# A change to a kernel

A Trainium2 kernel in raw Bass. Each change is traced through the code before it is run; then its result is given, and at the end why.

## The inputs

From the reference program:

~~~python
D_MODEL = 1024
BATCH = 1
SEQ = 256
DEPTH = 2
CTX_LEN = 256
GRID_W = 64
EPS = 1e-6
N_MOD = 6
HEAD_DIM = 64
ATTN_WIDTH = D_MODEL // 2
N_HEADS = ATTN_WIDTH // HEAD_DIM
N_KV_HEADS = 2
Q_PER_KV = N_HEADS // N_KV_HEADS
ROPE_THETA = 10000.0
ATTN_BLOCK = 128
SSD_WIDTH = D_MODEL - ATTN_WIDTH
SSD_HEAD_DIM = 64
SSD_HEADS = SSD_WIDTH // SSD_HEAD_DIM
SSD_GROUPS = 2
HEADS_PER_GROUP = SSD_HEADS // SSD_GROUPS
D_STATE = 128
CONV_WIDTH = 5
SSD_CHUNK = 128
D_FF = -(-8 * D_MODEL // (3 * 256)) * 256
Q_DIM = N_HEADS * HEAD_DIM
KV_DIM = N_KV_HEADS * HEAD_DIM
BC_DIM = SSD_GROUPS * D_STATE
XBC_DIM = SSD_WIDTH + 2 * BC_DIM
IN_DIM = Q_DIM + 2 * KV_DIM + SSD_WIDTH + XBC_DIM + SSD_HEADS
IN_SPLITS = (Q_DIM, Q_DIM + KV_DIM, Q_DIM + 2 * KV_DIM, Q_DIM + 2 * KV_DIM + SSD_WIDTH,
             Q_DIM + 2 * KV_DIM + SSD_WIDTH + XBC_DIM)
N_HEADS_2 = D_MODEL // HEAD_DIM
N_KV_HEADS_2 = 4
GROUP = N_HEADS_2 // N_KV_HEADS_2
RMS_EPS = 1e-6
NEG_INF = -1e30
def setup_inputs(seed=0):
    out = dict(first_inputs(seed))
    for name, value in second_inputs(seed + 1).items():
        if name != "x":
            out[name + "_2"] = value
    return out
def setup_inputs(seed=0):
    import zlib
    import numpy as np
    out = dict(_drawn_inputs(seed))
    spreads = {}
    factors = {'q_norm': 8.0,
     'k_norm': 8.0,
     'conv_b': 3.399,
     'd_skip': 2.742,
     'attn_gain_2': 3.714,
     'b_ada_2': 3.697,
     'kv_gain_2': 8.0,
     'b_kv_ada_2': 8.0,
     'cmp_pe_k_2': 5.642}
    for name, (base, spread) in spreads.items():
        noise = np.random.default_rng([zlib.crc32(name.encode()), seed]).standard_normal(out[name].shape)
        drawn = base * np.exp(spread * noise) if base else spread * noise
        out[name] = jnp.asarray(drawn.astype(out[name].dtype))
    for name, factor in factors.items():
        out[name] = (out[name] * factor).astype(out[name].dtype)
    return out
~~~

## The kernel

This version passes the check below. Parts that the changes do not touch are left out, as marked.

~~~python
import math
import numpy as np
import concourse.bass as bass
from concourse import mybir
F32 = mybir.dt.float32
I32 = mybir.dt.int32
U32 = mybir.dt.uint32
F32R = mybir.dt.float32r
ALU = mybir.AluOpType
ACT = mybir.ActivationFunctionType
AX = mybir.AxisListType.X
P = 128
D = 1024
KD = D // P
T = 256
NT = T // P
EPS = 1e-6
NEG = -1e30
TAKEN = -3e38
HD = 64
LAT, CTX = 0, 1
# ... lines 22 to 30 left out
ROPE_THETA = 10000.0
IDX_SCALE = 8 ** -0.5 * 64 ** -0.5
class Engine:
    def __init__(self, nc, engine, name):
        self.e, self.sem, self.n, self.met = engine, nc.alloc_semaphore(name), 0, {}
    def now(self):
        return (self.sem, self.n)
    def wait(self, *marks):
        for sem, value in marks:
            if value > self.met.get(sem.name, 0):
                self.e.wait_ge(sem, value)
                self.met[sem.name] = value
    def op(self, f, *a, after=(), **k):
        self.wait(*after, self.now())
        return self.free(f, *a, **k)
    def put(self, f, *a, after=(), **k):
        self.wait(*after)
        return self.free(f, *a, **k)
    def free(self, f, *a, **k):
        f(*a, **k).then_inc(self.sem, 1)
        self.n += 1
        return self.now()
class Slot:
    def __init__(self, nc, name, ap):
        self.ap, self.sem, self.n, self.reader = ap, nc.alloc_semaphore(name), 0, None
def bc(ap, axis, n):
    shape = list(ap.shape)
    return ap.unsqueeze(axis).broadcast_to(shape[:axis] + [n] + shape[axis:])
def constants():
    p = np.arange(P)
# ... lines 61 to 67 stand in the diff
    cos, sin = np.cos(ang.astype(np.float64)), np.sin(ang.astype(np.float64))
    tab = np.stack([np.concatenate([cos, cos], 1), np.concatenate([-sin, sin], 1)], 1)
    c["axial"] = tab.reshape(NT, P, 2, HD).transpose(1, 0, 2, 3).astype(np.float32)
    inv = np.float32(1.0) / (np.float32(ROPE_THETA) ** (np.arange(0, HD, 2, dtype=np.float32) / np.float32(HD)))
    c["inv"] = np.broadcast_to(inv.astype(np.float32), (P, 32)).copy()
    key = np.arange(T)
    tok = (np.arange(NT)[None, :] * P + p[:, None])
    c["causal"] = np.where(key[None, None, :] <= tok[:, :, None], 0.0, NEG).astype(np.float32)
    end = np.arange(NCMP) * CMPS + CMPL - 1
# ... lines 77 to 83 stand in the diff
    pe = Engine(nc, nc.tensor, "s_pe")
    ve = Engine(nc, nc.vector, "s_ve")
    ac = Engine(nc, nc.scalar, "s_ac")
    po = Engine(nc, nc.gpsimd, "s_po")
    v, a, t = nc.vector, nc.scalar, nc.tensor
    def sb(name, shape, dt=F32):
        return nc.alloc_sbuf_tensor(name, shape, dt)
    views = {}
    def sb_r(name, shape):
        buf = sb(name, shape)
        start = nc.sbuf_base - 4 * int(np.prod(shape[1:]))
        views[buf.name] = nc.alloc_sbuf_tensor_at(name + "_r", shape, F32R, offset=start)
        return buf
# ... lines 97 to 104 stand in the diff
    wide = sb_r("wide", [P, 5216])
    XT = sb_r("XT", [P, KD, T])
# ... lines 107 to 109 left out
    prow = sb("prow", [P, 2, D])
    grow = sb("grow", [P, 2, D])
# ... lines 112 to 114 left out
    psum = nc.alloc_psum_tensor("psum", [P, 8, 512], F32)
    bank_free = [[] for _ in range(8)]
    ccol = sb("ccol", [P, 3, KD])
    s_cond = nc.alloc_semaphore("s_cond")
# ... lines 119 to 127 stand in the diff
    const = {}
    s_par, s_late = nc.alloc_semaphore("s_par"), nc.alloc_semaphore("s_late")
    par, late = [0], [0]
    def param(dst, src):
        nc.scalar.dma_start(dst, src).then_inc(s_par, 16)
        par[0] += 16
# ... lines 134 to 188 stand in the diff
        marks = [e.now() for e in (pe, ve, ac)]
        for e in (pe, ve, ac):
            e.wait(*marks)
    def bank_for_pe(b):
        pe.wait(*bank_free[b])
        return psum[:, b, :]
    def read_by(b, *marks):
        bank_free[b] = list(marks)
    def load_rows(*pairs):
        ac.wait(ve.now(), ac.now())
        for dst, src in pairs:
            nc.scalar.dma_start(dst, src).then_inc(s_row, 16)
            rows[0] += 16
# ... lines 202 to 205 left out
    def fetch(slot, *pairs):
        if slot.reader:
            sp.wait(slot.reader)
        for dst, src in pairs:
# ... lines 210 to 229 stand in the diff
            slot = d_slots[ring["d"] % 2]
            ring["d"] += 1
        slot_at[n] = slot
# ... lines 233 to 290 stand in the diff
        return at_step[0]
    def fill(n):
        credit[0] = min(credit[0] + 0.5 * n, 8.0)
        while credit[0] >= 1:
# ... lines 295 to 373 stand in the diff
            grow_n[u] += 16
            asked.append(((job, s, blk), u))
    asked = []
    def take_gate():
        _, u = asked[0]
        return grow[:, u, :], (s_grow[u], grow_n[u])
    def gate_read():
        _, u = asked.pop(0)
# ... lines 382 to 386 left out
        ac.op(a.activation, dst, m_, ACT.Sqrt, after=[ve.now()])
        ve.op(v.reciprocal, dst, dst, after=[ac.now()])
# ... lines 389 to 394 left out
        part = (slice(4 * half, 4 * half + 4), slice(tt * P, (tt + 1) * P))
        hi, lo = px_hi[:, part[0], part[1]], XT[:, part[0], part[1]]
        ac.op(a.activation, one_pass(hi), src, ACT.Copy, after=[pe.now(), ve.now()])
        ve.op(low, lo, src, hi, after=[ac.now()])
    def normed_T(s, which, split=False):
        for tt in range(NT):
# ... lines 401 to 405 left out
            for half in range(2):
                bk = bank_for_pe(half)
                pe.wait(ac.now())
                for k in range(4):
                    pe.free(t.transpose, bk[:, k * P:(k + 1) * P], xn[:, 4 * half + k:D:KD], ident[:])
# ... lines 411 to 417 stand in the diff
                    split_x(tt, half, XT[:, 4 * half:4 * half + 4, tt * P:(tt + 1) * P])
# ... lines 419 to 429 left out
        hi, lo, w_hi, w_lo = (one_pass(z) for z in (hi, lo, w_hi, w_lo))
        t.matmul(out_, hi, w_hi, start=start, stop=False)
        t.matmul(out_, hi, w_lo, start=False, stop=False)
# ... lines 433 to 439 left out
    def begin_product(w, c0, c1):
        tiles = [(c, min(512, c1 - c)) for c in range(c0, c1, 512)]
        wv = w.rearrange("(p k) n -> p k n", k=KD)
        read = [None] * 2
        def next_tile(j):
# ... lines 445 to 450 left out
            for half, s in enumerate((slot, late)):
                ks = slice(4 * half, 4 * half + 4)
                nc.sync.dma_start(tile[:, ks, :], wv[:, ks, c:c + n]).then_inc(s.sem, 16)
# ... lines 454 to 456 left out
            for half, s in enumerate((slot, late)):
                lo = tile[:, 4 * half:4 * half + 4, :]
                his.append(spare[2 * u + half][:, 0:4 * n].rearrange("p (k n) -> p k n", k=4))
                ac.op(a.activation, one_pass(his[half]), lo, ACT.Copy, after=[(s.sem, s.n), *free])
# ... lines 461 to 469 left out
        x_split = ve.now()
# ... lines 471 to 698 left out
        exp_of, pv_of, turned, copied, outs = {}, {}, {}, {}, {}
# ... lines 700 to 764 left out
        buf = nc.alloc_sbuf_tensor_at(name, [P, n], F32, offset=pool0 + 4 * start)
        views[buf.name] = nc.alloc_sbuf_tensor_at(name + "_r", [P, n], F32R, offset=pool0 + 4 * start)
        return buf
    def meet4():
        marks = [e.now() for e in (pe, ve, ac, po)]
        for e in (pe, ve, ac, po):
            e.wait(*marks)
    def x_tile(t4):
        return x[:, CTX if t4 < 2 else LAT, t4 % 2, :]
    TB = 4
    xhi = at("xhi", 0, 4096)[:].rearrange("p (k q) -> p k q", k=KD)
    xlo = at("xlo", 4096, 4096)[:].rearrange("p (k q) -> p k q", k=KD)
    whi = [at(f"whi{u}", 8192 + 4096 * u, 4096) for u in range(2)]
    xnb = at("xnb", 12288, 2048)[:].rearrange("p (a n) -> p a n", a=2)
# ... lines 779 to 791 left out
    few = at("few", 30304, 128)[:]
# ... lines 793 to 805 left out
    def rstd_in(dst, m_, n):
        ve.op(v.tensor_scalar, m_, dst, 1.0 / n, EPS, ALU.mult, ALU.add, after=[ac.now()])
        ac.op(a.activation, dst, m_, ACT.Sqrt, after=[ve.now()])
        ve.op(v.reciprocal, dst, dst, after=[ac.now()])
        ve.op(v.tensor_tensor, m_, m_, dst, ALU.mult)
        ve.op(v.tensor_tensor, m_, m_, dst, ALU.mult)
        ve.op(v.tensor_scalar, m_, m_, -0.5, 1.5, ALU.mult, ALU.add)
        return ve.op(v.tensor_tensor, dst, dst, m_, ALU.mult)
    def joint_norm():
        ss = st[:, 0:4]
        for t4 in range(TB):
            ac.op(a.activation, xnb[:, t4 % 2], x_tile(t4), ACT.Square, accum_out=ss[:, t4:t4 + 1])
        known = rstd_in(ss, st[:, 4:8], D)
        turned, late = {}, None
        def remainder(part, rounded):
            ve.put(low, xlo[part], xlo[part], xhi[part], after=[rounded])
        for t4 in range(TB):
# ... lines 823 to 826 left out
            for half in range(2):
                b = 2 * (t4 % 2) + half
                bk = bank_for_pe(b)
                pe.wait(scaled)
                for k in range(4):
# ... lines 832 to 839 stand in the diff
                if late:
# ... lines 841 to 847 stand in the diff
        spans = [(XBC0, 512), (XBC0 + 512, 512), (Q0, 512), (K0, 256), (Z0, 512)]
        KV = 3
        tile_of, landed, split_of, slot_of_tile = {}, {}, {}, {}
        def fetch_tile(j):
            c, n = spans[j]
            width = 264 if j == KV else n
            slot = w_slot()
            late = w_late[w_slots.index(slot)]
            tile = slot.ap[:, 0:KD * width].rearrange("p (k n) -> p k n", k=KD)
            if slot.reader:
                sp.wait(slot.reader)
            for half, s in enumerate((slot, late)):
                ks = slice(4 * half, 4 * half + 4)
                nc.sync.dma_start(tile[:, ks, 0:n], w[:, ks, c:c + n]).then_inc(s.sem, 16)
                s.n += 16
                if j == KV:
                    nc.sync.dma_start(tile[:, ks, 256:264], w[:, ks, DT0:IN1]).then_inc(s.sem, 16)
                    s.n += 16
            tile_of[j], slot_of_tile[j], landed[j] = tile, slot, [(slot.sem, slot.n), (late.sem, late.n)]
        def hi_of_tile(j):
            width = 264 if j == KV else spans[j][1]
            return whi[j % 2][:, 0:KD * width].rearrange("p (k n) -> p k n", k=KD)
        def split_tile(j):
            split_of[j] = []
            hi, tile = hi_of_tile(j), tile_of[j]
            for half in range(2):
                ks = slice(4 * half, 4 * half + 4)
                rounded = ac.put(a.activation, one_pass(hi[:, ks]), tile[:, ks], ACT.Copy, after=[landed[j][half]])
                if j == 0:
                    split_of[j].append(po.put(nc.gpsimd.tensor_tensor, one_pass(tile[:, ks]), tile[:, ks],
# ... lines 878 to 883 stand in the diff
            acc = cacc[:, blk % 2, s0:2]
            ve.put(v.tensor_scalar, acc, xbcT[:, blk, s0:2, 0:T], convp[:, l, blk, 0:1], None, ALU.mult,
                   after=[evac[blk]] + ([silu_of[blk - 2]] if blk >= 2 else []))
            for j in range(1, 5):
                ve.op(v.scalar_tensor_tensor, acc, xbcT[:, blk, s0:2, j:j + T], convp[:, l, blk, j:j + 1], acc,
                      ALU.mult, ALU.add)
            silu_of[blk] = ac.put(a.activation, xbcT[:, blk, s0:2, 2:258], acc, ACT.Silu, bias=convp[:, l, blk, 5:6],
                                  after=[ve.now()])
        def turn_x(t4):
            s, c0 = t4 // 2, 2 + (t4 % 2) * P
            bk = bank_for_pe(4)
            pe.wait(silu_of[3])
# ... lines 896 to 898 left out
        def turn_b(s):
            bk = bank_for_pe(5)
            pe.wait(silu_of[5])
# ... lines 902 to 910 left out
        def norm_q():
            ac.wait(*[qs[p_] for p_ in range(first, TB)])
# ... lines 913 to 964 left out
        def sink(j, p_, b, n, done):
# ... lines 966 to 978 left out
            else:
                read_by(b, ac.put(a.activation, zs[:, p_, :], src, ACT.Silu, after=[done, qs["reduced"]]))
# ... lines 981 to 986 stand in the diff
                if p_ == 1:
                    split_tile(2)
                conv(4 + p_)
            elif j == 2:
                if p_ == 2:
                    split_tile(3)
                    turn_x(0)
                    turn_x(1)
# ... lines 995 to 997 left out
            elif j == KV:
# ... lines 999 to 1001 left out
                    norm_q()
# ... lines 1003 to 1008 stand in the diff
                    norm_k()
                if p_ == first + 1:
# ... lines 1011 to 1023 stand in the diff
            hi, tile = hi_of_tile(j), tile_of[j]
            for p_ in range(first if j in (2, 4) else 0, TB):
                b = nb % 4
                nb += 1
# ... lines 1028 to 1035 stand in the diff
                                       k == 0, k == KD - 1)
# ... lines 1037 to 1051 left out
        for t4 in range(first, TB):
# ... lines 1053 to 1061 left out
    def attend(first, cat4):
        units = [(t4, h0, T) for t4 in range(first, 2) for h0 in (0, 4)]
        units += [(t4, h0, 2 * T) for t4 in (2, 3) for h0 in (0, 2, 4, 6)]
        exp_of, turned, copied, pv_of, outs = {}, {}, {}, {}, {}
        def scores(u):
            t4, h0, nk = units[u]
            nj, g, buf = 512 // nk, h0 // 4, u % 2
            pe.wait(*bank_free[0], *bank_free[1])
# ... lines 1070 to 1135 left out
        flat = dts.rearrange("p n d t h -> p n (d t h)")
        acum, tot, ea, cd, dte, wde = (dts[:, n] for n in (0, 1, 2, 3, 4, 7))
        bk = bank_for_pe(6)
        for d in range(2):
            pe.free(t.matmul, bk[:, 32 * d:32 * d + 32], tri[:, d, :], flat[:, 6, 32 * d:32 * d + 32], start=True, stop=True)
        summed = pe.free(t.matmul, bk[:, 64:128], ones[:], flat[:, 6, :], start=True, stop=True)
# ... lines 1142 to 1144 left out
        ac.put(a.activation, dte, dte, ACT.Exp, after=[ve.now()])
# ... lines 1146 to 1165 left out
        for n, (d, t4) in enumerate(chain):
# ... lines 1167 to 1185 left out
        for t4 in range(first, TB):
# ... lines 1187 to 1246 left out
        for t4 in range(first, TB):
# ... lines 1248 to 1252 left out
        first = 0 if l == 0 else 2
# ... lines 1254 to 1269 left out
        slot = w_slot()
        late = w_late[w_slots.index(slot)]
# ... lines 1272 to 1274 left out
        for half, s in enumerate((slot, late)):
# ... lines 1276 to 1279 left out
    def joint_out(l, cat4, keep, fetched):
        first = 0 if l == 0 else 2
# ... lines 1282 to 1285 left out
        his, split_of = [whi[u][:].rearrange("p (k n) -> p k n", k=KD) for u in range(2)], {}
        tiles = {0: fetched}
        def split_tile(j):
            slot, tile, landed = tiles[j]
            split_of[j] = []
            for half in range(2):
                ks = slice(4 * half, 4 * half + 4)
                rounded = ac.put(a.activation, one_pass(his[j][:, ks]), tile[:, ks], ACT.Copy, after=[landed[half]])
                if j == 0:
                    split_of[j].append(po.put(nc.gpsimd.tensor_tensor, one_pass(tile[:, ks]), tile[:, ks],
                                              one_pass(his[j][:, ks]), ALU.subtract, after=[rounded]))
                else:
                    split_of[j].append(ve.put(low, tile[:, ks], tile[:, ks], his[j][:, ks], after=[rounded]))
        split_tile(0)
        for t4 in range(first, TB):
# ... lines 1301 to 1311 left out
        x_split = ve.now()
# ... lines 1313 to 1319 left out
        nb, out_of, where = 0, {}, {}
        for j in range(2):
            slot, tile, landed = tiles[j]
            for t4 in range(first, TB):
# ... lines 1324 to 1327 left out
                for k in range(KD):
                    if k % 4 == 0:
                        pe.wait(split_of[j][k // 4], x_split)
# ... lines 1331 to 1338 left out
                if j == 1:
# ... lines 1340 to 1344 left out
                    known = rstd_in(ss, st[:, 8 + t4:9 + t4], D)
# ... lines 1346 to 1349 left out
            slot.reader = pe.now()
# ... lines 1351 to 1367 stand in the diff
            add_normed(s, 1)
    meet4()
    off = [0]
# ... lines 1371 to 1377 stand in the diff
    proj2 = wide[:, 0:NT * IN2].rearrange("p (t n) -> p t n", t=NT)
# ... lines 1379 to 1388 left out
    normed_T(LAT, 0, split=True)
# ... lines 1390 to 1418 left out
        for _ in range(TOPK // 8):
# ... lines 1420 to 1429 left out
    add_gated(acc_tile)
# ... lines 1431 to 1438 stand in the diff
    spare[0:2] = [arena[:, 0:2048], arena[:, 2048:4096]]
    spare[2] = arena[:, 6144:8192]
    kv = wide[:, 0:NT * 1536].rearrange("p (t n) -> p t n", t=NT)
# ... lines 1442 to 1456 left out
    normed_T(LAT, 2, split=True)
# ... lines 1458 to 1480 left out
        slot = w_slot()
        tile = slot.ap[:].rearrange("p (c n) -> p c n", c=16)
        pe.wait(fetch(slot, (tile, i["cmp_w1_%s_2" % "kv"[n]].rearrange("(c p) n -> p c n", p=P))))
        bk = bank_for_pe(3)
# ... lines 1485 to 1488 left out
        slot.reader = pe.now()
        ac.op(a.activation, hid[0:60], bk[0:60, 0:256], ACT.Gelu_apprx_tanh, after=[pe.now()])
        read_by(3, ac.now())
        bk = bank_for_pe(2)
# ... lines 1493 to 1497 left out
        bk = bank_for_pe(3)
# ... lines 1499 to 1511 left out
    normed_T(LAT, 0, split=True)
# ... lines 1513 to 1517 left out
    ve.op(v.tensor_scalar, gcf, gcf, 1.0, None, ALU.add, after=[ac.now()])
    ve.op(v.reciprocal, gcf, gcf)
    for tt in range(NT):
        bk = bank_for_pe(0)
# ... lines 1522 to 1526 left out
        ve.op(v.tensor_scalar, pc, s3, 0.125, None, ALU.mult, after=[pe.now()])
# ... lines 1528 to 1531 left out
        ac.op(a.activation, pc, pc, ACT.Exp, after=[ve.now()])
# ... lines 1533 to 1581 left out
        for half in range(2):
# ... lines 1583 to 1617 left out
        bk = bank_for_pe(4)
# ... lines 1619 to 1638 left out
    bk = bank_for_pe(4)
# ... lines 1640 to 1653 left out
        for half in range(2):
# ... lines 1655 to 2101 left out
        ss = st[:, tt:tt + 1]
# ... lines 2103 to 2117 left out
def kernel(**inputs):
# ... lines 2119 to 2123 left out
    arrays, args = {}, {}
    for name in NAMES:
        a = _np.ascontiguousarray(inputs[name])
        arrays["in_" + name] = a
        args[name] = nc.dram_tensor("in_" + name, a.shape, _mybir.dt.from_np(a.dtype), kind="ExternalInput").ap()
# ... lines 2129 to 2132 left out
~~~

## The check

Each version is built for the chip and then run in the instruction-level simulator with its race detector on. The run must end, and the outputs must be finite and agree with the reference within bounds. A version can fail by a data race, a semaphore race, a deadlock, NaN or inf, wrong values, a read of memory that it has not written, or a refusal by the build. The simulator fills memory that was never written with NaN and refuses most reads of bytes that still belong to an earlier tile.

## Change 1, to the kernel above

~~~diff
--- before.py
+++ after.py
@@ -61,7 +61,6 @@
     tri = (p[:, None] <= p[None, :]).astype(np.float32)
     c = {"ident": np.eye(P, dtype=np.float32), "ones": np.ones((P, P), np.float32)}
     c["tri"] = np.stack([tri, tri.T], 1)
-    c["trineg"] = np.where(c["tri"] > 0, 0.0, NEG).astype(np.float32)
     pos = np.arange(T)
     fr = (np.float32(ROPE_THETA) ** (-np.arange(16, dtype=np.float32) / np.float32(16))).astype(np.float32)
     ang = np.concatenate([(pos // 64).astype(np.float32)[:, None] * fr, (pos % 64).astype(np.float32)[:, None] * fr], 1)
@@ -77,7 +76,8 @@
     ok = end[None, None, :] <= tok[:, :, None]
     c["cmpmask"] = np.stack([np.where(ok, 0.0, NEG), ok], 2).astype(np.float32)
     c["iota"] = np.broadcast_to(np.arange(P, dtype=np.float32), (P, P)).copy()
-    c["row"] = (p[:, None] % 32 == np.arange(4)[None, :]).astype(np.float32)
+    at_row = np.array([32 * g + r for g in range(4) for r in range(2)] + [32 * g + 2 for g in range(4)])
+    c["sel"] = (p[:, None] == at_row[None, :]).astype(np.float32)
     return c
 def build(nc, i, out):
     sp = Engine(nc, nc.sync, "s_sp")
@@ -97,8 +97,7 @@
     def one_pass(ap):
         return bass.AP(tensor=views[ap.tensor.name], offset=ap.offset, ap=ap.ap)
     x = sb("x", [P, 2, NT, D])
-    stage = sb("stage", [2, 2 * 512])
-    parts4 = sb("parts4", [P, 512])
+    stage = sb("stage", [P, 2, 512])
     pool0 = nc.sbuf_base
     arena = sb_r("arena", [P, 11904])
     work = sb_r("work", [P, 3072])
@@ -119,9 +118,10 @@
     for n, name in enumerate(["c", "c_ctx", "c_2"]):
         src = i[name] if name == "c_ctx" else i[name][0]
         nc.scalar.dma_start(ccol[:, n, :], src.rearrange("(p k) -> p k", k=KD)).then_inc(s_cond, 16)
-    row = sb("c_row", [P, 4])
-    nc.scalar.dma_start(row[:], nc.inline_tensor(constants()["row"], name="k_row").ap()).then_inc(s_cond, 16)
+    sel = sb("c_sel", [P, 12])
+    nc.scalar.dma_start(sel[:], nc.inline_tensor(constants()["sel"], name="k_sel").ap()).then_inc(s_cond, 16)
     cs = sb("cs", [P, KD, 32])
+    staged = ve.op(v.memset, stage[:], 0.0)
     ac.wait(ve.op(v.memset, cs[:], 0.0))
     conditioned = ac.op(a.activation, cs[:].rearrange("p k c -> p c k")[:, 0:3, :], ccol[:], ACT.Silu,
                         after=[(s_cond, 64)])
@@ -134,55 +134,58 @@
     def late_param(dst, src):
         nc.gpsimd.dma_start(dst, src).then_inc(s_late, 16)
         late[0] += 16
-    posi = sb("posi", [P, NT], I32)
-    with nc.allow_non_contiguous_dma(reason="256 positions"):
-        param(posi[:], i["positions_2"][0].rearrange("(t p) -> p t", p=P))
-    for name, arr in constants().items():
-        if name == "row":
-            continue
-        flat = arr.reshape(arr.shape[0], -1)
-        buf = sb("c_" + name, list(flat.shape))
-        const[name] = buf
-        (param if name in ("ident", "inv") else late_param)(buf[:], nc.inline_tensor(flat, name="k_" + name).ap())
+    for s, name in ((CTX, "ctx"), (LAT, "x")):
+        param(x[:, s], i[name][0].rearrange("(t p) d -> p t d", p=P))
+    arrays = constants()
+    for name in arrays:
+        if name != "sel":
+            const[name] = sb("c_" + name, list(arrays[name].reshape(P, -1).shape))
+    param(const["ident"][:], nc.inline_tensor(arrays["ident"], name="k_ident").ap())
     ident, ones = const["ident"], const["ones"]
     tri = const["tri"][:].rearrange("p (d i) -> p d i", d=2)
-    trineg = const["trineg"][:].rearrange("p (d i) -> p d i", d=2)
     axial = const["axial"][:].rearrange("p (t c h) -> p t c h", t=NT, c=2)
     causal = const["causal"][:].rearrange("p (t k) -> p t k", t=NT)
     cmpmask = const["cmpmask"][:].rearrange("p (t c n) -> p t c n", t=NT, c=2)
-    for s, name in ((CTX, "ctx"), (LAT, "x")):
-        param(x[:, s], i[name][0].rearrange("(t p) d -> p t d", p=P))
     gcol = sb("gcol", [P, 9, KD])
     gains = [("norm_mix_pre", 0), ("norm_mix_pre", 1), ("norm_ffn_pre", 0), ("norm_ffn_pre", 1),
              ("attn_gain_2", 0), ("attn_gain_2", 1), ("ffn_gain_2", 0), ("ffn_gain_2", 1), ("kv_gain_2", None)]
     for n, (name, l) in enumerate(gains):
         src = i[name] if l is None else i[name][l]
         param(gcol[:, n, :], src.rearrange("(p k) -> p k", k=KD))
+    posi = sb("posi", [P, NT], I32)
     qkn = sb("qkn", [P, 2, 2, HD])
     dtp = sb("dtp", [P, 2, 3, 2, 8])
     ssdn = sb("ssdn", [P, 512])
-    tapsb = work[:, 1024:3072].rearrange("p (l n) -> p l n", l=2)
-    for l in range(2):
-        param(tapsb[0:5, l, :], i["conv_w"][l])
-        param(tapsb[5:6, l, :], i["conv_b"][l:l + 1])
-        late_param(qkn[:, l, 0, :], i["q_norm"][l].partition_broadcast(P))
-        late_param(qkn[:, l, 1, :], i["k_norm"][l].partition_broadcast(P))
-        for d, way in enumerate(("fwd", "bwd")):
-            late_param(dtp[:, l, 0, d, :], i["dt_bias_" + way][l].partition_broadcast(P))
-            late_param(dtp[:, l, 1, d, :], i["a_log_" + way][l].partition_broadcast(P))
-        late_param(dtp[:, l, 2, 0, :], i["d_skip"][l].partition_broadcast(P))
     wr = sb("wr", [P, KD, NEXP])
-    late_param(wr[:], i["moe_w_router_2"][0].rearrange("(p k) e -> p k e", k=KD))
     w2 = sb("w2", [P, 2, 2, HD])
     pe16 = sb("pe16", [16, 2, P])
-    for n, kv in enumerate("kv"):
-        late_param(w2[:, n], i[f"cmp_w2_{kv}_2"].rearrange("(c p) d -> p c d", p=P))
-        param(pe16[:, n, :], i[f"cmp_pe_{kv}_2"].rearrange("(c a) d -> c (a d)", a=2))
     convp = sb("convp", [P, 2, KD, 6])
-    col = sb("col", [P, 2, 3, 2, KD])
     st = sb("st", [P, 64])
     rope2 = sb("rope2", [P, NT, 2, HD])
-    params, lates = (s_par, par[0]), (s_late, late[0])
+    pe2 = sb("pe2", [P, 2, 16])
+    tapsb = prow
+    def ask_late_params():
+        for l in range(2):
+            late_param(tapsb[0:5, l, :], i["conv_w"][l])
+            late_param(tapsb[5:6, l, :], i["conv_b"][l:l + 1])
+        for l in range(2):
+            late_param(qkn[:, l, 0, :], i["q_norm"][l].partition_broadcast(P))
+            late_param(qkn[:, l, 1, :], i["k_norm"][l].partition_broadcast(P))
+            for d, way in enumerate(("fwd", "bwd")):
+                late_param(dtp[:, l, 0, d, :], i["dt_bias_" + way][l].partition_broadcast(P))
+                late_param(dtp[:, l, 1, d, :], i["a_log_" + way][l].partition_broadcast(P))
+            late_param(dtp[:, l, 2, 0, :], i["d_skip"][l].partition_broadcast(P))
+        for name in arrays:
+            if name not in ("sel", "ident"):
+                late_param(const[name][:], nc.inline_tensor(arrays[name].reshape(P, -1), name="k_" + name).ap())
+        with nc.allow_non_contiguous_dma(reason="256 positions"):
+            late_param(posi[:], i["positions_2"][0].rearrange("(t p) -> p t", p=P))
+        late_param(wr[:], i["moe_w_router_2"][0].rearrange("(p k) e -> p k e", k=KD))
+        for n, kv in enumerate("kv"):
+            late_param(w2[:, n], i[f"cmp_w2_{kv}_2"].rearrange("(c p) d -> p c d", p=P))
+            late_param(pe16[:, n, :], i[f"cmp_pe_{kv}_2"].rearrange("(c a) d -> c (a d)", a=2))
+        return (s_late, late[0])
+    params = (s_par, par[0])
     s_row = nc.alloc_semaphore("s_row")
     rows = [0]
     def meet():
@@ -210,20 +213,24 @@
             nc.sync.dma_start(dst, src).then_inc(slot.sem, 16)
             slot.n += 16
         return (slot.sem, slot.n)
-    NSTAGE = 2
-    s_bias = [nc.alloc_semaphore(f"s_bias{u}") for u in range(NSTAGE)]
-    s_kept = [nc.alloc_semaphore(f"s_kept{u}") for u in range(NSTAGE)]
-    kept_n, bias_n = [0] * NSTAGE, [0] * NSTAGE
-    jobs = [("mod0", i["w_mod"][0], i["b_mod"][0], 12, 0, 2), ("mod1", i["w_mod"][1], i["b_mod"][1], 12, 0, 2),
-            ("ada0", i["w_ada_2"][0], i["b_ada_2"][0], 12, 2, 1),
-            ("kv", i["w_kv_ada_2"], i["b_kv_ada_2"], 4, 2, 1), ("ada1", i["w_ada_2"][1], i["b_ada_2"][1], 12, 2, 1)]
-    row_of = {j[0]: nc.dram_tensor("rows_" + j[0], (j[5], j[3] * 512), F32).ap() for j in jobs}
-    ended = {}
+    s_bias = [nc.alloc_semaphore(f"s_bias{u}") for u in range(2)]
+    s_kept = [nc.alloc_semaphore(f"s_kept{u}") for u in range(2)]
+    kept_n, bias_n, turned_out = [0, 0], [0, 0], [staged, staged]
+    jobs = [("mod0", i["w_mod"][0], i["b_mod"][0], 3, 0, 2, (0, 2)), ("mod1", i["w_mod"][1], i["b_mod"][1], 3, 0, 2, (1, 3)),
+            ("ada0", i["w_ada_2"][0], i["b_ada_2"][0], 3, 2, 1, (4, 6)),
+            ("kv", i["w_kv_ada_2"], i["b_kv_ada_2"], 1, 2, 1, (8,)),
+            ("ada1", i["w_ada_2"][1], i["b_ada_2"][1], 3, 2, 1, (5, 7))]
+    row_of, col_of = {}, {}
+    for (name, w, b, nt, first, m, gs) in jobs:
+        col_of[name] = sb("col_" + name, [P, len(gs), m, 2, KD])
+        if nt == 3:
+            row_of[name] = nc.dram_tensor("rows_" + name, (m, 6 * D), F32).ap()
+    stored, known_cols = {}, {}
     mod_tiles = [(job, j) for job in jobs for j in range(job[3])]
-    slot_at, ahead, allow_ahead = {}, [0], [True]
-    FIRST = 8
+    slot_at, ahead, allow_ahead, last_half = {}, [0], [True], [None]
+    FIRST, MB = 8, 7
     def fetch_half(n):
-        (name, w, b, nt, first, m), j = mod_tiles[n // 2]
+        (name, w, b, nt, first, m, gs), j = mod_tiles[n // KD]
         if n < FIRST and n % 4 >= 2:
             slot = w_slots[n % 2]
         else:
@@ -233,58 +240,85 @@
         if slot.reader:
             sp.wait(slot.reader)
         wv = w.rearrange("(p k) n -> p k n", k=KD)
-        nc.sync.dma_start(slot.ap[:, 0:2048].rearrange("p (k n) -> p k n", k=4),
-                          wv[:, 4 * (n % 2):4 * (n % 2) + 4, j * 512:(j + 1) * 512]).then_inc(slot.sem, 16)
+        nc.sync.dma_start(slot.ap[:, 0:2048], wv[:, n % KD, j * 2048:(j + 1) * 2048]).then_inc(slot.sem, 16)
         slot.n += 16
     def look_ahead(n):
-        while ahead[0] <= min(n, 2 * len(mod_tiles) - 1):
+        while ahead[0] <= min(n, KD * len(mod_tiles) - 1):
             fetch_half(ahead[0])
             ahead[0] += 1
     def load_bias(q):
         if q < len(mod_tiles):
-            (name, w, b, nt, first, m), j = mod_tiles[q]
-            u = q % NSTAGE
-            po.wait((s_kept[u], kept_n[u]))
-            nc.gpsimd.dma_start(stage[0:m, u * 512:(u + 1) * 512], b[j * 512:(j + 1) * 512].partition_broadcast(m)).then_inc(
-                s_bias[u], 16)
-            bias_n[u] += 16
-    def store_rows(q, summed):
-        (name, w, b, nt, first, m), j = mod_tiles[q]
-        u = q % NSTAGE
-        po.wait(summed)
-        nc.gpsimd.dma_start(row_of[name][0:m, j * 512:(j + 1) * 512], stage[0:m, u * 512:(u + 1) * 512]).then_inc(s_kept[u], 16)
-        kept_n[u] += 16
-        ended[name, j] = [(s_kept[x_], kept_n[x_]) for x_ in range(NSTAGE)]
+            (name, w, b, nt, first, m, gs), j = mod_tiles[q]
+            u = q % 2
+            po.wait((s_kept[u], kept_n[u]), turned_out[u])
+            for g in range(4):
+                c0 = (4 * j + g) * 512
+                nc.gpsimd.dma_start(stage[32 * g + first:32 * g + first + m, u, :], b[c0:c0 + 512].partition_broadcast(m)).then_inc(
+                    s_bias[u], 16)
+            bias_n[u] += 64
+    def store_gates(q, summed):
+        (name, w, b, nt, first, m, gs), j = mod_tiles[q]
+        u = q % 2
+        if nt == 3 and j > 0:
+            po.wait(summed)
+            for g in ((0, 1) if j == 1 else (2, 3)):
+                c0 = (4 * j + g) * 512
+                nc.gpsimd.dma_start(row_of[name][0:m, c0:c0 + 512], stage[32 * g + first:32 * g + first + m, u, :]).then_inc(
+                    s_kept[u], 16)
+            kept_n[u] += 32
+            stored[name, j] = (s_kept[u], kept_n[u])
     def modulations():
         load_bias(0)
-        for q, ((name, w, b, nt, first, m), j) in enumerate(mod_tiles):
-            u = q % NSTAGE
-            rows_ = stage[0:m, u * 512:(u + 1) * 512]
-            bank = 6 + q % 2 if 2 * q < FIRST else 7
-            for half in range(2):
-                n = 2 * q + half
+        fresh = True
+        for q, ((name, w, b, nt, first, m, gs), j) in enumerate(mod_tiles):
+            u = q % 2
+            if q > 0:
+                load_bias(q)
+            for k in range(KD):
+                n = KD * q + k
                 look_ahead(n if not allow_ahead[0] else max(min(n + 3, FIRST - 1), n + 1))
                 slot = slot_at.pop(n)
                 pe.wait((slot.sem, slot.n))
-                if half == 0:
-                    pe.wait(*bank_free[bank])
-                for k in range(4):
-                    mm = t.matmul(psum[32 * k:32 * k + 32, bank, :], cs[:, 4 * half + k, :], slot.ap[:, k * 512:(k + 1) * 512],
-                                  start=(half == 0), stop=(half == 1), tile_position=(0, 32 * k))
+                if fresh:
+                    pe.wait(*bank_free[MB])
+                ends = k == KD - 1 or n == last_half[0]
+                for g in range(4):
+                    mm = t.matmul(psum[32 * g:32 * g + 32, MB, :], cs[:, k, :], slot.ap[:, g * 512:(g + 1) * 512],
+                                  start=fresh, stop=ends, tile_position=(0, 32 * g))
                 mm.then_inc(pe.sem, 1)
                 pe.n += 1
                 slot.reader = pe.now()
-                if half == 1:
-                    parted = ve.op(v.tensor_copy, parts4[:], psum[:, bank, :], after=[pe.now()])
+                fresh = ends
+                if ends:
+                    summed = ve.op(v.tensor_tensor, stage[:, u], stage[:, u], psum[:, MB, :], ALU.add,
+                                   after=[pe.now(), (s_bias[u], bias_n[u])])
+                    read_by(MB, summed)
                 yield ("half", n)
-            load_bias(q + 1)
-            pe.wait(parted)
-            pe.free(t.matmul, psum[0:m, bank, :], row[:, first:first + m], parts4[:], start=True, stop=True)
-            summed = ve.op(v.tensor_tensor, rows_, rows_, psum[0:m, bank, :], ALU.add, after=[pe.now(), (s_bias[u], bias_n[u])])
-            read_by(bank, summed)
-            store_rows(q, summed)
+            store_gates(q, summed)
+            pe.wait(summed)
+            nw = 4 * m
+            for k in range(KD):
+                for half in range(2):
+                    turned = pe.free(t.matmul, psum[HD * half:HD * half + HD, MB, k * nw:(k + 1) * nw], stage[:, u, k:512:KD],
+                                     sel[:, 0:8] if m == 2 else sel[:, 8:12], start=True, stop=True, tile_position=(0, HD * half))
+            turned_out[u] = turned
+            cols = psum[:, MB, 0:KD * nw].rearrange("p (k g s) -> p g s k", k=KD, g=4)
+            for c, pair, which in {0: ((1, 0, 0), (0, 1, 0)), 1: ((1, 1, 1),), 2: ((0, 0, 1),)}[j]:
+                for half in range(2):
+                    part = slice(HD * half, HD * half + HD)
+                    dst, src = col_of[name][part, which, :, c, :], cols[part, 2 * pair + half]
+                    if c == 0:
+                        ve.put(v.scalar_tensor_tensor, dst, src, 1.0, bc(gcol[part, gs[which], :], 1, m), ALU.add, ALU.mult,
+                               after=[turned, params])
+                    else:
+                        ve.put(v.tensor_copy, dst, src, after=[turned])
+            known_cols[name, j] = ve.now()
+            read_by(MB, ve.now())
             yield ("tile", q)
     progress = modulations()
+    pe.wait(conditioned)
+    next(progress)
+    lates = ask_late_params()
     at_step, credit = [None], [0.0]
     def mod_step():
         at_step[0] = next(progress, None)
@@ -295,79 +329,71 @@
             credit[0] -= 1
             mod_step()
     def mod_until(job, tile):
-        while (job, tile) not in ended:
+        while (job, tile) not in known_cols:
             mod_step()
     def settle():
         allow_ahead[0] = False
-        while at_step[0] and at_step[0] != ("tile", ahead[0] // 2 - 1) or (at_step[0] and ahead[0] % 2):
+        last_half[0] = ahead[0] - 1
+        while slot_at:
             mod_step()
+        last_half[0] = None
         allow_ahead[0] = True
-    pe.wait(conditioned)
-    mod_until("mod0", 1)
-    for e in (pe, ve, ac):
-        e.wait(params)
-    for l in range(2):
-        bk = bank_for_pe(l)
-        for k in range(KD):
-            pe.free(t.transpose, bk[:, 6 * k:6 * k + 6], tapsb[0:6, l, k * P:(k + 1) * P], ident[0:6, 0:6])
-        ve.op(v.tensor_copy, convp[:, l], bk[:, 0:48].rearrange("p (k j) -> p k j", j=6), after=[pe.now()])
-        read_by(l, ve.now())
-    pe2 = sb("pe2", [P, 2, 16])
-    bk = bank_for_pe(2)
-    for n in range(2):
-        pe.free(t.transpose, bk[:, 16 * n:16 * n + 16], pe16[:, n, :], ident[0:16, 0:16])
-    ve.op(v.tensor_copy, pe2[:], bk[:, 0:32].rearrange("p (a b) -> p a b", a=2), after=[pe.now()])
-    read_by(2, ve.now())
-    tw = work[:, 0:512].rearrange("p (n t f) -> p n t f", n=8, t=NT)
-    ang, kk, r, rc, m = (tw[:, n] for n in range(5))
-    c1, c2 = 6.28125, float(np.float32(0.0019350052))
-    c3 = 2 * math.pi - c1 - c2
-    magic = 12582912.0
-    posf = st[:, 0:NT]
-    ve.op(v.tensor_copy, posf, posi[:])
-    for n in range(NT):
-        ve.op(v.tensor_scalar, ang[:, n], const["inv"][:], posf[:, n:n + 1], None, ALU.mult)
-    ve.op(v.tensor_scalar, kk, ang, 1 / (2 * math.pi), magic, ALU.mult, ALU.add)
-    ve.op(v.tensor_scalar, kk, kk, magic, None, ALU.subtract)
-    ve.op(v.scalar_tensor_tensor, r, kk, -c1, ang, ALU.mult, ALU.add)
-    ve.op(v.scalar_tensor_tensor, r, kk, -c2, r, ALU.mult, ALU.add)
-    ve.op(v.scalar_tensor_tensor, r, kk, -c3, r, ALU.mult, ALU.add)
-    ve.op(v.tensor_scalar, rc, r, math.pi / 2, None, ALU.add)
-    ve.op(v.tensor_scalar, m, rc, math.pi, -2 * math.pi, ALU.is_gt, ALU.mult)
-    ve.op(v.tensor_tensor, rc, rc, m, ALU.add)
-    lim = 3.1415925
-    for s in (r, rc):
-        ve.op(v.tensor_scalar, s, s, lim, -lim, ALU.min, ALU.max)
-    ac.op(a.activation, rope2[:, :, 0, 0:32], rc, ACT.Sin, after=[ve.now()])
-    ac.op(a.activation, rope2[:, :, 0, 32:64], rc, ACT.Sin)
-    ac.op(a.activation, rope2[:, :, 1, 32:64], r, ACT.Sin)
-    ve.op(v.tensor_scalar, rope2[:, :, 1, 0:32], rope2[:, :, 1, 32:64], -1.0, None, ALU.mult, after=[ac.now()])
-    s_col = nc.alloc_semaphore("s_col")
-    cols_n = [0]
+    def prepare(lates):
+        for e in (pe, ve, ac, po):
+            e.wait(lates)
+        for l in range(2):
+            bk = bank_for_pe(4 + l)
+            for k in range(KD):
+                turned = pe.free(t.transpose, bk[:, 6 * k:6 * k + 6], tapsb[0:6, l, k * P:(k + 1) * P], ident[0:6, 0:6])
+            ve.put(v.tensor_copy, convp[:, l], bk[:, 0:48].rearrange("p (k j) -> p k j", j=6), after=[turned])
+            read_by(4 + l, ve.now())
+        bk = bank_for_pe(6)
+        for n in range(2):
+            turned = pe.free(t.transpose, bk[:, 16 * n:16 * n + 16], pe16[:, n, :], ident[0:16, 0:16])
+        ve.put(v.tensor_copy, pe2[:], bk[:, 0:32].rearrange("p (a b) -> p a b", a=2), after=[turned])
+        read_by(6, ve.now())
+    def rotations():
+        tw = grow[:, 0, 0:512].rearrange("p (n t f) -> p n t f", n=8, t=NT)
+        ang, kk, r, rc, m = (tw[:, n] for n in range(5))
+        c1, c2 = 6.28125, float(np.float32(0.0019350052))
+        c3 = 2 * math.pi - c1 - c2
+        magic = 12582912.0
+        posf = few[:, 0:NT]
+        ve.op(v.tensor_copy, posf, posi[:])
+        for n in range(NT):
+            ve.op(v.tensor_scalar, ang[:, n], const["inv"][:], posf[:, n:n + 1], None, ALU.mult)
+        ve.op(v.tensor_scalar, kk, ang, 1 / (2 * math.pi), magic, ALU.mult, ALU.add)
+        ve.op(v.tensor_scalar, kk, kk, magic, None, ALU.subtract)
+        ve.op(v.scalar_tensor_tensor, r, kk, -c1, ang, ALU.mult, ALU.add)
+        ve.op(v.scalar_tensor_tensor, r, kk, -c2, r, ALU.mult, ALU.add)
+        ve.op(v.scalar_tensor_tensor, r, kk, -c3, r, ALU.mult, ALU.add)
+        ve.op(v.tensor_scalar, rc, r, math.pi / 2, None, ALU.add)
+        ve.op(v.tensor_scalar, m, rc, math.pi, -2 * math.pi, ALU.is_gt, ALU.mult)
+        ve.op(v.tensor_tensor, rc, rc, m, ALU.add)
+        lim = 3.1415925
+        for s in (r, rc):
+            ve.op(v.tensor_scalar, s, s, lim, -lim, ALU.min, ALU.max)
+        ac.op(a.activation, rope2[:, :, 0, 0:32], rc, ACT.Sin, after=[ve.now()])
+        ac.op(a.activation, rope2[:, :, 0, 32:64], rc, ACT.Sin)
+        ac.op(a.activation, rope2[:, :, 1, 32:64], r, ACT.Sin)
+        ve.op(v.tensor_scalar, rope2[:, :, 1, 0:32], rope2[:, :, 1, 32:64], -1.0, None, ALU.mult, after=[ac.now()])
     s_grow = [nc.alloc_semaphore(f"s_grow{u}") for u in range(2)]
     grow_n, grow_of, grow_free = [0, 0], [], [None, None]
-    def load_columns(job, m, tile, *parts):
-        mod_until(job, tile)
-        ac.wait(*ended[job, tile], ve.now(), ac.now())
-        for which, blk, gain in parts:
-            for s in range(m):
-                for c, row in ((1, blk), (0, blk + 1)):
-                    nc.scalar.dma_start(col[:, s, which, c, :], row_of[job][s, row * D:(row + 1) * D].rearrange(
-                        "(p k) -> p k", k=KD)).then_inc(s_col, 16)
-                    cols_n[0] += 16
-        for which, blk, gain in parts:
-            for s in range(m):
-                c0 = col[:, s, which, 0, :]
-                ve.op(v.scalar_tensor_tensor, c0, c0, 1.0, gcol[:, gain, :], ALU.add, ALU.mult, after=[(s_col, cols_n[0])])
+    cols_for = {}
+    def load_columns(job, *parts):
+        for which, tile, at_ in parts:
+            mod_until(job, tile)
+            cols_for[which] = col_of[job][:, at_]
+            ve.wait(known_cols[job, tile])
     def ask_gates(job, *uses):
-        mod_until(job, 2 * max(blk for s, blk in uses) + 1)
+        mod_until(job, 2 if max(blk for s, blk in uses) == 5 else 1)
         grow_of.extend((job, s, blk) for s, blk in uses)
         for u in range(2):
             next_gate(u)
     def next_gate(u):
         if grow_of and len([1 for x_ in asked if x_[1] == u]) == 0:
             job, s, blk = grow_of.pop(0)
-            po.wait(*ended[job, 2 * blk + 1])
+            po.wait(stored[job, 1 if blk == 2 else 2])
             if grow_free[u]:
                 po.wait(grow_free[u])
             nc.gpsimd.dma_start(grow[:, u, :], row_of[job][s, blk * D:(blk + 1) * D].partition_broadcast(P)).then_inc(s_grow[u], 16)
@@ -411,7 +437,7 @@
                 for k in range(4):
                     kk_ = 4 * half + k
                     ve.op(v.tensor_scalar, XT[:, kk_, tt * P:(tt + 1) * P], bk[:, k * P:(k + 1) * P],
-                          col[:, s, which, 0, kk_:kk_ + 1], col[:, s, which, 1, kk_:kk_ + 1],
+                          cols_for[which][:, s, 0, kk_:kk_ + 1], cols_for[which][:, s, 1, kk_:kk_ + 1],
                           ALU.mult, ALU.add, after=[pe.now()])
                 read_by(half, ve.now())
                 if split:
@@ -832,8 +858,8 @@
                     turned[t4] = pe.free(t.transpose, bk[:, k * P:(k + 1) * P], xb[:, 4 * half + k:D:KD], ident[:])
                 for k in range(4):
                     kk_ = 4 * half + k
-                    ve.put(v.tensor_scalar, xlo[:, kk_, q], bk[:, k * P:(k + 1) * P], col[:, s, 0, 0, kk_:kk_ + 1],
-                           col[:, s, 0, 1, kk_:kk_ + 1], ALU.mult, ALU.add, after=[turned[t4]])
+                    ve.put(v.tensor_scalar, xlo[:, kk_, q], bk[:, k * P:(k + 1) * P], cols_for[0][:, s, 0, kk_:kk_ + 1],
+                           cols_for[0][:, s, 1, kk_:kk_ + 1], ALU.mult, ALU.add, after=[turned[t4]])
                 read_by(b, ve.now())
                 part = (slice(0, P), slice(4 * half, 4 * half + 4), q)
                 rounded = ac.put(a.activation, one_pass(xhi[part]), xlo[part], ACT.Copy, after=[ve.now()])
@@ -841,7 +867,40 @@
                     remainder(*late)
                 late = (part, rounded)
         remainder(*late)
-        return ve.now()
+        return [ve.now()] * KD
+    def norm_ahead():
+        ss = st[:, 0:4]
+        for t4 in range(TB):
+            ac.op(a.activation, xnb[:, t4 % 2], x_tile(t4), ACT.Square, accum_out=ss[:, t4:t4 + 1], after=[params])
+        known, turned = rstd_in(ss, st[:, 4:8], D), {}
+        pe.wait(params)
+        for t4 in range(TB):
+            mod_step()
+            q, xb = slice(t4 * P, (t4 + 1) * P), xnb[:, t4 % 2]
+            scaled = ac.op(a.activation, xb, x_tile(t4), ACT.Copy, scale=ss[:, t4:t4 + 1],
+                           after=[known] + ([turned[t4 - 2]] if t4 >= 2 else []))
+            for half in range(2):
+                b = 2 * (t4 % 2) + half
+                bk = bank_for_pe(b)
+                pe.wait(scaled)
+                for k in range(4):
+                    turned[t4] = pe.free(t.transpose, bk[:, k * P:(k + 1) * P], xb[:, 4 * half + k:D:KD], ident[:])
+                read_by(b, ve.put(v.tensor_copy, xlo[:, 4 * half:4 * half + 4, q], bk.rearrange("p (k q) -> p k q", k=4),
+                                  after=[turned[t4]]))
+    def modulate_ahead(between_):
+        marks, late = [], None
+        for k in range(KD):
+            for s, q in ((CTX, slice(0, T)), (LAT, slice(T, 2 * T))):
+                ve.put(v.tensor_scalar, xlo[:, k, q], xlo[:, k, q], cols_for[0][:, s, 0, k:k + 1], cols_for[0][:, s, 1, k:k + 1],
+                       ALU.mult, ALU.add, after=[ve.now()])
+            rounded = ac.put(a.activation, one_pass(xhi[:, k]), xlo[:, k], ACT.Copy, after=[ve.now()])
+            if late:
+                marks.append(ve.put(low, xlo[:, k - 1], xlo[:, k - 1], xhi[:, k - 1], after=[late]))
+            late = rounded
+            if k == 3:
+                between_()
+        marks.append(ve.put(low, xlo[:, KD - 1], xlo[:, KD - 1], xhi[:, KD - 1], after=[late]))
+        return marks
     def joint_in(l):
         w = i["w_in"][l].rearrange("(p k) n -> p k n", k=KD)
         first = 0 if l == 0 else 2
@@ -878,6 +937,14 @@
                                               one_pass(hi[:, ks]), ALU.subtract, after=[rounded]))
                 else:
                     split_of[j].append(ve.put(low, tile[:, ks], tile[:, ks], hi[:, ks], after=[rounded]))
+        def split_first(half):
+            hi, tile, ks = hi_of_tile(0), tile_of[0], slice(4 * half, 4 * half + 4)
+            rounded = ac.put(a.activation, one_pass(hi[:, ks]), tile[:, ks], ACT.Copy, after=[landed[0][half]])
+            if half == 0:
+                split_of[0] = [po.put(nc.gpsimd.tensor_tensor, one_pass(tile[:, ks]), tile[:, ks], one_pass(hi[:, ks]),
+                                      ALU.subtract, after=[rounded])]
+            else:
+                split_of[0].append(ve.put(low, tile[:, ks], tile[:, ks], hi[:, ks], after=[rounded]))
         evac, silu_of, qs, ks_ = {}, {}, {}, {}
         def conv(blk):
             s0 = 1 if l == 1 and blk >= 6 else 0
@@ -981,6 +1048,9 @@
         def between(j, p_):
             if j == 0:
                 if p_ == 0:
+                    if l == 0:
+                        ac.wait(x_split[KD - 1])
+                        prepare(lates)
                     split_tile(1)
                 conv(p_)
             elif j == 1:
@@ -1003,6 +1073,9 @@
                 if p_ == 1:
                     split_tile(4)
                 if p_ == 3:
+                    if l == 0:
+                        ac.op(a.activation, dtp[:, :, 1], dtp[:, :, 1], ACT.Exp)
+                        ve.op(v.tensor_scalar, dtp[:, :, 1], dtp[:, :, 1], -1.0, None, ALU.mult, after=[ac.now()])
                     step_sizes()
             else:
                 if p_ == first:
@@ -1011,13 +1084,25 @@
                     turn_rope(qd[:, 2:4, :].rearrange("p t (h f) -> p t h f", f=HD), qrot, 8)
                 if p_ == 3:
                     turn_k()
-        meet4()
-        fetch_tile(0)
-        fetch_tile(1)
         for c0 in (0, 258):
             ve.put(v.memset, xbcT[:, :, :, c0:c0 + 2], 0.0)
-        x_split = joint_norm()
-        split_tile(0)
+        if l == 0:
+            for _ in range(3):
+                mod_step()
+            norm_ahead()
+            load_columns("mod0", (0, 0, 0))
+            fetch_tile(0)
+            fetch_tile(1)
+            split_first(0)
+            x_split = modulate_ahead(lambda: split_first(1))
+        else:
+            load_columns("mod1", (0, 0, 0))
+            load_rows((ssdn[:], i["ssd_norm"][l].partition_broadcast(P)))
+            meet4()
+            fetch_tile(0)
+            fetch_tile(1)
+            x_split = joint_norm()
+            split_tile(0)
         nb = 0
         for j, (c, n) in enumerate(spans):
             width = 264 if j == KV else n
@@ -1028,8 +1113,7 @@
                 bk = bank_for_pe(b)
                 q = slice(p_ * P, (p_ + 1) * P)
                 for k in range(KD):
-                    if k % 4 == 0:
-                        pe.wait(split_of[j][k // 4], x_split)
+                    pe.wait(split_of[j][k // 4], x_split[k])
                     if j < 2:
                         c0 = T if l == 1 and j == 1 and p_ >= 2 else 0
                         mm = products3(bk[:, c0:512], hi[:, k, q], tile[:, k, q], xhi[:, k, c0:512], xlo[:, k, c0:512],
@@ -1351,17 +1435,13 @@
         for u in range(2 if l == 0 else 1):
             gate_read()
         meet4()
-    for e in (pe, ve, ac, po):
-        e.wait(lates)
-    ac.op(a.activation, dtp[:, :, 1], dtp[:, :, 1], ACT.Exp)
-    ve.op(v.tensor_scalar, dtp[:, :, 1], dtp[:, :, 1], -1.0, None, ALU.mult, after=[ac.now()])
     for l in range(2):
-        job = f"mod{l}"
-        load_columns(job, 2, 3, (0, 0, l))
-        load_rows((ssdn[:], i["ssd_norm"][l].partition_broadcast(P)))
         joint_in(l)
+        if l == 0:
+            rotations()
+            load_rows((ssdn[:], i["ssd_norm"][l].partition_broadcast(P)))
         joint_out(l, *joint_mix(l))
-        load_columns(job, 2, 9, (1, 3, 2 + l))
+        load_columns(f"mod{l}", (1, 1, 1), (1, 2, 1))
         for s in ((CTX, LAT) if l == 0 else (LAT,)):
             normed_T(s, 1)
             dense(i["w_gate"][l], i["w_up"][l], i["w_down"][l])
@@ -1371,7 +1451,7 @@
     def cut(n):
         off[0] += n
         return arena[:, off[0] - n:off[0]]
-    load_columns("ada0", 1, 11, (0, 0, 4), (1, 3, 6))
+    load_columns("ada0", (0, 0, 0), (1, 1, 1), (1, 2, 1))
     ask_gates("ada0", (0, 2), (0, 5))
     off[0] = 0
     spare[1:3] = [arena[:, 2048:4096], arena[:, 6144:8192]]
@@ -1431,8 +1511,8 @@
     normed_T(LAT, 1)
     dense(i["ffn_w_gate_2"][0], i["ffn_w_up_2"][0], i["ffn_w_down_2"][0])
     add_gated(acc_tile)
-    load_columns("kv", 1, 3, (2, 0, 8))
-    load_columns("ada1", 1, 11, (0, 0, 5), (1, 3, 7))
+    load_columns("kv", (2, 0, 0))
+    load_columns("ada1", (0, 0, 0), (1, 1, 1), (1, 2, 1))
     ask_gates("ada1", (0, 2), (0, 5))
     meet()
     off[0] = keep
~~~

### Trace

1. Hunks in order.
- constants: `trineg` dropped; `row` [P,4] becomes `sel` [P,12].
- `stage` becomes [P,2,512]; `parts4` goes.
- `sel` loaded on `s_cond`; `staged` memset on VectorE.
- Params: `s_par` keeps x, ident, gcol; the rest moves to `s_late`; `tapsb = prow`; `col` goes.
- Jobs: tiles of 2048 columns, 8 fetches each; `col_of`, `stored`, `known_cols`; bank `MB`=7.
- `fetch_half`, `load_bias`, `store_gates`, `modulations`: `s_bias` +64, `s_kept` +32; columns turned on PE.
- `settle`, `prepare` (banks 4, 5, 6), `rotations` (`grow`, `few`), `load_columns`, gates.
- `normed_T`, `joint_norm`: read `cols_for`.
- New `norm_ahead`, `modulate_ahead`, `split_first` (xnb, xlo, xhi, whi, banks 0 to 3).
- `between`: `prepare` at j=0, dtp Exp at j=KV.
- `joint_in` prologue: the `xbcT` memset now precedes `meet4`; PE waits `x_split[k]`.
- Main loop: the `lates` waits go; new `load_columns` calls.

2. `s_cond` still gets four DMAs, matching `(s_cond, 64)`; `pe.wait(conditioned)` covers `sel`. Space: `parts4` (512 words) and `trineg` (256) go, while `col` (96) becomes 64+64+32+16+32 = 208, so SBUF use shrinks. Any remaining use of `trineg` would be in left-out lines.

3. Can a fetch overwrite an unread slot?
- n=0 fetches 0..3 into d0, d1, w0, w1.
- n=1 fetches 4 into d0, whose reader was set at n=0; n=2 fetches 5 into d1.
- n=3 and n=4 fetch 6 and 7 into w0 and w1, read at n=2 and n=3.
- n=7 fetches 8 into d0 (reader n=4); from there fetches alternate one ahead.
`sp.wait(slot.reader)` closes each case, and `slot.n` is 16 at n=0 and 32 at n=4.

4. Accumulation in bank 7. Each g writes partitions 32g..32g+31 with `start=fresh`. The Trainium skill, "PSUM — Partial Sum Buffer", states that groups in different quadrants of one bank are independent. All 128×512 values are written before `summed` reads them, and that read takes one PSUM input. A mid-tile `ends` adds the partial sum into `stage` and sets `fresh`, so the next group waits `bank_free[MB]`. Rows of `stage` without a bias start at zero and stay finite; `sel` multiplies them by 0.

5. Bias and gates. `load_bias` waits `turned_out[u]` (first `staged`) and `s_kept[u]`; four DMAs give 64, and the wait is for the full total. Gate stores: j=1, g=0,1 covers columns 2048..3071 (blk 2); j=2, g=2,3 covers 5120..6143 (blk 5). `next_gate` maps blk 2 to tile 1 and otherwise to tile 2. `s_kept`: q=1 gives u=1 32, q=2 gives u=0 32, q=4 gives u=0 64 after `load_bias(4)` waited for 32. No wait can be met by foreign increments.

6. Column mapping. `stage[:, u, k:512:KD]` is [128,64]; the output is [64, 4m] at partition 0 or 64, matching `tile_position`. Element p·8+k of a 1024 row lies in chunk `2*pair + half`, which is what `cols[part, 2 * pair + half]` selects. Tile 0 gives shift (c=1, blk 0) and scale (c=0, blk 1); tile 1 pair 1 is blk 3; tile 2 pair 0 is blk 4. This equals the old `(1, blk), (0, blk + 1)`. Shapes are [64,m,8] on all three operands, and `ve.wait(known_cols[job, tile])` orders the later reads. One doubt: these matmuls wait `summed`, which `read_by(MB, summed)` has just put in `bank_free[MB]`, and `settle` may now stop at k=7. The callers of `settle` are left out.

7. `norm_ahead`. ScalarE has `after=[params]`, PE has `pe.wait(params)`. Steps: n=0 at setup, n=1..3 before, n=4..7 inside, then the tile step. xb reuse waits `turned[t4 - 2]`; the `xlo` copies wait `turned[t4]`; banks go through `read_by`. `modulate_ahead` carries `after=[ve.now()]`, and `low` waits `late`. It returns 7+1 = 8 marks. xnb (12288..14335) overlaps whi[1] (12288..16383); `ac.wait(x_split[KD - 1])` comes after VectorE waited the last `turned`, which orders `split_tile(1)`. whi[0] ends at 12287, clear of xnb.

8. Who writes `convp` before its first read? Formerly `ve.op(v.tensor_copy, convp[:, l], ...)` ran at setup, followed by many `ve.op` self-waits. Now the VectorE stream in `between(0, 0)` for l=0 is:
- `e.wait(lates)`, a DMA semaphore;
- `ve.put(v.tensor_copy, convp[:, 0], ..., after=[turned])`, then the same for `convp[:, 1]` and `pe2`; all wait on PE only;
- `split_tile(1)`: two `ve.put(low, ..., after=[rounded])`. `rounded` is `ac.put(..., after=[landed[j][half]])`; ScalarE's latest printed VectorE wait is `x_split[7]`, older than the copies;
- `conv(0)`: `ve.put(v.tensor_scalar, acc, xbcT[...], convp[:, l, blk, 0:1], ..., after=[evac[blk]])`.
`put` does not wait on `self.now()`. `evac[0]` must already exist when `conv(0)` is traced; neither `prepare` nor `split_tile` sets it, so it predates the copy. `read_by(4 + l, ...)` only records a mark for PE. The first self-wait is the `ve.op` at j=1, one instruction after the read. The Trainium skill, "VectorE: DVE Perf Modes", states that a same-engine read-after-write needs a semaphore and that a pointer scalar can be read stale; it also records that an intervening op hid the effect on the chip. Four ops intervene, so the values may well be right, but no semaphore links the write of `convp[:, 0, 0, 0:1]` to this read. That is an unordered pair on every schedule.

9. Remaining places.
- `prepare` reads `tapsb` and `pe16` after `lates`, and enters banks 4 to 6 through `bank_for_pe`.
- The dtp Exp follows `lates` on ScalarE; the ordering of its negation with `step_sizes` is in left-out lines.
- For l=1 the `xbcT` memset is a `ve.put` with no wait, ahead of `meet4`; what those bytes alias is left out. It comes later than step 8.
- `rotations` writes `grow[:, 0]` and `few[:, 0:2]`; the first gate DMA has `grow_free` None, and the call site of `ask_gates` for mod0 is left out. Also later.
- The new `load_columns` calls select `col_of[job][:, at_]` with at_ inside `len(gs)`, including 0 for kv.

10. Weighing. Indices, semaphore totals, shapes and space hold in the printed lines. The matmuls in bank 7 after `settle`, the early memset and the `grow` reuse are possible races that hinge on unseen lines; the latter two come after `between(0, 0)`. The `convp` write and read on VectorE are fully printed, lack any semaphore, and occur at the first projection tile of layer 0. The remaining doubt is whether the detector accepts queue order across four intervening ops; the Trainium skill does not say. The forecast is a data race on `convp`.

Verdict before the run: it fails with a data race (chance of passing: 22 in 100).

### Result

The version failed with a data race.

~~~text
RaceCondition: Single-core race (core 0)
READ(convp) without proper synchronization with prior op WRITE(convp) which is DVE instruction #49, but this READ is only synchronized with DVE instructions through #48.
Prior Instruction I-495 : DVE TensorCopy wait:S[s_pe]>=66 out=[dt.float32@convp_set:[[96, 128], [1, 48]]] in=[dt.float32@psum_set+2048:[[4096, 128], [1, 48]]]  update:S[s_ve]++1
Current Instruction I-518 : DVE TensorScalarPtr out=[dt.float32@cacc_151_set:[[1024, 128], [1, 512]]] in=[dt.float32@xbcT_143_set:[[4160, 128], [260, 2], [1, 256]], dt.float32@convp_set:[[96, 128], [1, 1]]] op0=AluOpType.mult reverse0=False op1=AluOpType.bypass reverse1=False apply_transpose=False is_tensor_scalar_addr=False is_scalar_tensor_tensor=False is_tensor_tensor_scan=False negate_second_output=False  update:S[s_ve]++1
~~~

## Trying a fix

Step 8 found this fault. VectorE #49 is the `convp[:, 0]` copy out of bank 4 (`psum` offset 2048 = 4 × 512); the read reached only #48. `prepare` can supply the missing own-semaphore wait. Placed after its last copy, that wait covers both layers' `convp` and `pe2`.

~~~diff
--- before.py
+++ after.py
@@ -353,4 +353,5 @@
         ve.put(v.tensor_copy, pe2[:], bk[:, 0:32].rearrange("p (a b) -> p a b", a=2), after=[turned])
         read_by(6, ve.now())
+        ve.wait(ve.now())
     def rotations():
         tw = grow[:, 0, 0:512].rearrange("p (n t f) -> p n t f", n=8, t=NT)
~~~

`ve.wait(ve.now())` makes VectorE wait for all three copies before `split_tile(1)` and `conv(0)`, so the read in the message is ordered. The marks belong to issued instructions whose PE producers need nothing later, so no deadlock or count arises. The remaining risk is a fault hidden behind this one: the turning matmuls in bank 7 after `settle`, the early `xbcT` memset in layer 1, or `grow` in `rotations`. Chance of passing: 68 in 100.

The patched version read memory that it had not written, or went out of bounds.

~~~text
RuntimeError: Attempt to read data for sbuf tensor btok_157 (id: 88) accessed memory that's potentially conflicting with
  - grow (line 90, 
~~~

### A second try, on top of the first

The first cause holds: the race on `convp` is gone and a fault it hid shows. The message, cut after `grow (line 90, `, says a read of `btok_157` met bytes owned by `grow`. The `at` tiles are overlays placed from `pool0`, so `btok` likely shares bytes with `grow`, is filled by `turn_b` in `joint_in` and read in `joint_mix`. The change calls `rotations()` between those two, and its `tw` overwrites `grow[:, 0, 0:512]`. A repair needs scratch space that is free at the time of the call. `prow` still holds `tapsb` intact when `prepare` reads it, over columns 0 to 1023, and no taps are needed afterwards. Calling `rotations()` there with scratch in `prow` avoids `grow`; `posf` moves there as well, away from the overlay `few`.

~~~diff
--- before.py
+++ after.py
@@ -355,10 +355,10 @@
         ve.wait(ve.now())
     def rotations():
-        tw = grow[:, 0, 0:512].rearrange("p (n t f) -> p n t f", n=8, t=NT)
+        tw = prow[:, 0, 0:512].rearrange("p (n t f) -> p n t f", n=8, t=NT)
         ang, kk, r, rc, m = (tw[:, n] for n in range(5))
         c1, c2 = 6.28125, float(np.float32(0.0019350052))
         c3 = 2 * math.pi - c1 - c2
         magic = 12582912.0
-        posf = few[:, 0:NT]
+        posf = prow[:, 0, 512:512 + NT]
         ve.op(v.tensor_copy, posf, posi[:])
         for n in range(NT):
@@ -1053,4 +1053,7 @@
                         ac.wait(x_split[KD - 1])
                         prepare(lates)
+                        rotations()
+                        for e in (pe, ve, ac, po):
+                            e.wait(ve.now(), ac.now())
                     split_tile(1)
                 conv(p_)
@@ -1440,5 +1443,4 @@
         joint_in(l)
         if l == 0:
-            rotations()
             load_rows((ssdn[:], i["ssd_norm"][l].partition_broadcast(P)))
         joint_out(l, *joint_mix(l))
~~~

`rotations` no longer touches `grow` or `few`, and it runs before `turn_b` fills `btok`. VectorE has waited for the tap transposes and for `lates`, so overwriting `prow` and reading `posi` and `inv` are ordered; the four waits order later reuse and name only issued instructions. The risks are a live tile overlapping `prow` outside the tap partitions' evidence, and hidden faults in left-out lines, such as bank 7 after `settle` or the layer 1 memset. Chance of passing: 66 in 100.

The patched version passed the check.

The run confirms that both faults are gone, but not on a chip, where it was not run. The patch cures them and adds more order than needed: PE and Pool also wait for `rotations()`. No run tested that loop or `posf`'s move alone, nor the new scratch place apart from the new call place. `btok`'s place and its filling by `turn_b` were guesses, and that `prow` is free at the new call rests on left-out lines; the run agrees with it. The taps fill columns 0 to 1023 of both halves of `prow`, one half for each layer, not of one half alone. "overwrites `grow[:, 0, 0:512]`": five of `tw`'s eight parts are written, columns 0 to 319.

## Why change 1 failed

The race follows from the check's rule: queue order on VectorE alone does not order a read after an earlier write of the same bytes, and `put` waits only on its `after` list. Before the change the copy was a `ve.op` at setup, and the self-waiting `ve.op` calls of the rotation code stood between it and `conv`.

The second fault has another rule: scratch on bytes that tiles share must not be written before the last read of what lies there, and nothing else may be written there until the last read of the scratch. Before the change the rotation code ran at setup with `work` and `st` as scratch, ahead of everything that `joint_in` leaves for `joint_mix`. The change moved it between the two and onto `grow`. A wait for earlier work at that call would not help, because `joint_mix` reads afterwards what `rotations` has overwritten; the scratch has to move in place or in time.

The page that step 8 names reports stale pointer scalars between consecutive VectorE instructions, and that one intervening instruction removed the effect. Four intervene in the `convp` case, so harm on a chip is unclear (not run).

The trace in hindsight. The forecast was right about the first fault, and step 8 decided it. The result settles step 10's doubt: the detector does not accept queue order across intervening instructions. Step 8's reading of `evac[0]` rested on left-out lines of `sink`; the empty wait on I-518 agrees with it.

The failing run stopped before `rotations`, and the first try then met the second fault at a later read of `btok`. Step 9 had listed the write to `grow[:, 0]`, but weighed it against the first gate DMA; the conflict was with `btok`. Asking which tiles placed from `pool0` are live between `joint_in` and `joint_mix` would have led to it, though their offsets are in left-out lines.

Step 6 (`settle` and `bank_free[MB]`) and step 9 (the early `xbcT` memset, the dtp negation) also rested on left-out lines. The patched version keeps that code and passed, so the detector raised no race there; that settles nothing for the chip.

To carry over. When a write moves from setup to just before its first use, or changes from a self-waiting helper to one that does not self-wait, list the waits on that engine between the write and the first read. A VectorE read after a VectorE write still needs a semaphore wait or an explicit drain that covers the write. When the moved code uses scratch space, also list what is live on those bytes at the new place.
